# A change to a kernel

A Trainium2 kernel in Tile. Each change is traced through the code before it is run; then its result is given, and at the end why.

## The inputs

From the reference program:

~~~python
D_MODEL = 1024
BATCH = 1
SEQ = 512
DEPTH = 2
POOL_WIDTH = D_MODEL // 4
FOURIER_WIDTH = D_MODEL // 4
ATTN_WIDTH = D_MODEL // 2
POOL_WINDOWS = (2, 4, 8, 16)
N_POOL_GROUPS = len(POOL_WINDOWS)
POOL_GROUP_DIM = POOL_WIDTH // N_POOL_GROUPS
N_FOURIER_GROUPS = 4
FOURIER_GROUP_DIM = FOURIER_WIDTH // N_FOURIER_GROUPS
ATTN_HEADS = 4
ATTN_HEAD_DIM = ATTN_WIDTH // (2 * ATTN_HEADS)
ATTN_V_DIM = 2 * ATTN_HEAD_DIM
Q_BLOCK = 128
D_FF = 2816
IN_COLS = POOL_WIDTH + FOURIER_WIDTH + 3 * ATTN_WIDTH
NORM_EPS = 1e-6
N_MIXERS = 2
N_NSA_LAYERS = (DEPTH + 1) // 2
N_HGRN_LAYERS = DEPTH // 2
NSA_HEADS = 16
NSA_KV_GROUPS = 4
NSA_GROUP_SIZE = NSA_HEADS // NSA_KV_GROUPS
NSA_HEAD_DIM = D_MODEL // NSA_HEADS
NSA_Q_DIM = NSA_HEADS * NSA_HEAD_DIM
NSA_KV_DIM = NSA_KV_GROUPS * NSA_HEAD_DIM
NSA_IN_DIM = NSA_Q_DIM + 6 * NSA_KV_DIM + 3 * NSA_HEADS
CMP_BLOCK = 32
CMP_STRIDE = 16
SEL_BLOCK = 64
N_SELECT = 8
WINDOW = 512
Q_BLOCK_2 = 32
FORCED_SCORE = 1.0e4
def setup_inputs(seed=0):
    out = dict(first_inputs(seed))
    for name, value in second_inputs(seed + 1).items():
        if name != "x":
            out[name + "_2"] = value
    return out
def setup_inputs(seed=0):
    import zlib
    import numpy as np
    out = dict(_drawn_inputs(seed))
    spreads = {}
    factors = {'ada_b_2': 3.345,
     'norm_g_2': 4.691,
     'nsa_q_gain_2': 8.0,
     'nsa_k_gain_2': 8.0,
     'nsa_cmp_pe_2': 8.0,
     'hgrn_lower_bounds_2': 8.0,
     'hgrn_out_gain_2': 8.0}
    for name, (base, spread) in spreads.items():
        noise = np.random.default_rng([zlib.crc32(name.encode()), seed]).standard_normal(out[name].shape)
        drawn = base * np.exp(spread * noise) if base else spread * noise
        out[name] = jnp.asarray(drawn.astype(out[name].dtype))
    for name, factor in factors.items():
        out[name] = (out[name] * factor).astype(out[name].dtype)
    return out
~~~

## The kernel

This version passes the check below. Parts that the changes do not touch are left out, as marked.

~~~python
import math
from contextlib import ExitStack
import numpy as np
import concourse.bass as bass
import concourse.tile as tile
from concourse import mybir
from concourse.masks import make_identity
F32 = mybir.dt.float32
F32R = mybir.dt.float32r
I32 = mybir.dt.int32
AF = mybir.ActivationFunctionType
OP = mybir.AluOpType
AX = mybir.AxisListType
PSUM = bass.MemoryType.PSUM
P = 128
T = 512
D = 1024
KD = D // P
FF = 2816
EPS = 1e-6
DEPTH = 2
NB2 = 24
MRAW = 7
def constants():
# ... lines 25 to 30 left out
    for g in range(2):
        s = slice(64 * g, 64 * g + 64)
        ccs[0, s, s] = np.cos(ang64) * norm
        ccs[1, s, s] = -np.sin(ang64) * norm
    inv = np.zeros((2, P, T))
    for g, w in enumerate((2, 4, 8, 16)):
        left = w // 2
        right = w - 1 - left
        cnt = np.minimum(n + right + 1, T) - np.maximum(n - left, 0)
        inv[g // 2, 64 * (g % 2):64 * (g % 2) + 64] = (1.0 / cnt)[None]
    y = np.arange(7 * P)
    dist = -np.abs(np.arange(P)[:, None] - (y[None, :] - 3 * P))
    z = np.arange(5 * P)
    d = z - (P - 1)
# ... lines 45 to 59 left out
    out = {
        "k_tri": t[:, None] < t[None],
        "k_e128": np.tile(P * np.arange(32), (P, 1)),
        "k_tok": np.concatenate([tok, tok + T], 1) - 2047,
        "k_iota": np.tile(n, (P, 1)),
        "k_lvl": np.tile(np.stack(sm, 1), (4, 1, 1)),
# ... lines 66 to 68 left out
        "k_dft64": ccs,
        "k_inv": inv,
        "k_dist": dist,
    }
    return {k: np.ascontiguousarray(v, dtype=np.float32) for k, v in out.items()}
class Net:
    def __init__(self, tc, ctx, a):
        self.tc, self.nc, self.a = tc, tc.nc, a
        self.ctx = ctx
        self.sb = ctx.enter_context(tc.tile_pool(name="sb", bufs=1))
        self.ps = ctx.enter_context(tc.tile_pool(name="ps", bufs=1, space=PSUM))
        self.dram = ctx.enter_context(tc.tile_pool(name="dram", bufs=1, space=bass.MemoryType.DRAM))
        self.n = 0
        self.raw = {}
        self.routers, self.mods, self.yd, self.ahead = {}, {}, [], False
    def t(self, tag, shape=(P, T), dt=F32, bufs=1, pool=None):
        self.n += 1
        return (pool or self.sb).tile(list(shape), dt, tag=tag, name=f"{tag}_{self.n}", bufs=bufs)
    def p(self, tag, shape=(P, T)):
        self.n += 1
        bufs = {"mm": 3, "at": 3, "tr": 1, "ms": 1}[tag]
        return self.ps.tile(list(shape), F32, tag=tag, name=f"{tag}_{self.n}", bufs=bufs)
    def setup(self):
# ... lines 92 to 111 left out
        for l in range(DEPTH):
            for name in ("ffn1_norm", "mix_norm", "ffn2_norm"):
                put((name, l), a[name][l])
            put(("pool_scale", l), a["pool_scale"][l])
            put(("attn_head_norm", l), a["attn_head_norm"][l])
        put("final_norm", a["final_norm"])
# ... lines 118 to 135 left out
        t, at, _ = self.stacks[-1]
# ... lines 137 to 145 left out
    def flush(self):
        nc = self.nc
        t = self.stacks[-1][0]
        pt = self.p("ms")
        nc.tensor.transpose(pt[:, :P], t, self.ident)
        c = self.t(f"cols{len(self.stacks)}", (P, P))
        nc.vector.tensor_copy(c, pt[:, :P])
        self.stacks[-1][2] = c
    def col(self, name, k=0, n=1):
        i, at = self.col_at[name]
        return self.stacks[i][2][:, at + k:at + k + n]
    def rawtile(self, key, ap, kt, cols):
        if key not in self.raw:
            t = self.t("raw", (P, 2048), bufs=3)
            v = t[:, :kt * cols].rearrange("p (k n) -> p k n", k=kt)
            self.nc.sync.dma_start(v, ap.rearrange("(k p) n -> p k n", p=P))
            self.raw[key] = v
        return self.raw[key]
    def split(self, src, kt, cols):
        nc = self.nc
        hi = self.t("hi", (P, 1024), F32R, bufs=3)[:, :kt * cols].rearrange("p (k n) -> p k n", k=kt)
        lo = self.t("lo", (P, 1024), F32R, bufs=3)[:, :kt * cols].rearrange("p (k n) -> p k n", k=kt)
        nc.scalar.activation(hi, src, AF.Copy)
        nc.vector.tensor_tensor(lo, src, hi, op=OP.subtract)
        return hi, lo
    def wcols(self, name, w, c0, k0=0, kt=KD):
        u = c0 // 256 * 256
        n = min(256, w.shape[1] - u)
        r = self.rawtile((name, u, k0), w[k0 * P:(k0 + kt) * P, u:u + n], kt, n)
        m = min(P, w.shape[1] - c0)
        return self.split(r[:, :, c0 - u:c0 - u + m], kt, m)
    def mm3(self, out, lhs, rhs, first=True, last=True):
        nc = self.nc
        n = len(lhs)
        for k in range(n):
            (lh, ll), (rh, rl) = lhs[k], rhs[k]
            nc.tensor.matmul(out, lh, rh, start=first and k == 0, stop=False)
            nc.tensor.matmul(out, lh, rl, start=False, stop=False)
            nc.tensor.matmul(out, ll, rh, start=False, stop=last and k == n - 1)
    def lin_t(self, out, w, xs, first=True, last=True):
        hi, lo = w
        n = hi.shape[1]
        self.mm3(out, [(hi[:, k, :], lo[:, k, :]) for k in range(n)], xs, first, last)
    def stack(self, f, tag, bufs, pool, scale=None):
        nc = self.nc
        d = self.t("dup", (P, 544), bufs=2)[:, :T]
        for j in range(2):
            nc.sync.dma_start(d[64 * j:64 * j + 64, :], f)
        q = self.t(tag, dt=F32R, bufs=bufs, pool=pool)
        nc.scalar.activation(q, d, AF.Copy)
        nc.gpsimd.tensor_tensor(q[64:, :], d[64:, :], q[64:, :], op=OP.subtract)
        return q
# ... lines 198 to 201 left out
        at = 0
# ... lines 203 to 212 left out
    def score(self, out, q, ks, c, last=True):
        for x in range(2):
            self.nc.tensor.matmul(out, q, ks[x][:, c], start=x == 0, stop=last and x == 1)
    def rsqrt(self, out, src, tag, shape):
        nc = self.nc
        v = self.t(tag + "v", shape, bufs=2)
        h = self.t(tag + "h", shape, bufs=2)
        nc.vector.tensor_scalar(v, src, EPS, None, op0=OP.add)
        nc.vector.tensor_scalar(h.bitcast(I32), v.bitcast(I32), 1, None, op0=OP.arith_shift_right)
        nc.vector.tensor_scalar(out.bitcast(I32), h.bitcast(I32), -1, 0x5F3759DF, op0=OP.mult, op1=OP.add)
        for _ in range(3):
            nc.vector.tensor_tensor(h, out, out, op=OP.mult)
            nc.vector.scalar_tensor_tensor(h, h, -0.5, v, op0=OP.mult, op1=OP.mult)
            nc.vector.scalar_tensor_tensor(out, h, 1.5, out, op0=OP.add, op1=OP.mult)
    def rms_col(self, acc, weight):
        nc = self.nc
        pv = self.p("ms")
        for i in range(4):
            nc.tensor.matmul(pv[:, i:i + 1], acc[:, i * P:i * P + P], weight, start=True, stop=True)
        y = self.t("rcol", (P, 4), bufs=3)
        self.rsqrt(y, pv[:, :4], "rs", (P, 4))
        return y
    def rms_row(self, y, copy=True):
        nc = self.nc
        dg = self.t("tmp", bufs=6)
        for i in range(4):
            nc.vector.tensor_scalar(dg[:, i * P:i * P + P], self.ident, y[:, i:i + 1], None, op0=OP.mult)
        pb = self.p("ms")
        nc.tensor.matmul(pb, self.ones, dg, start=True, stop=True)
        if not copy:
            return pb
        rb = self.t("rb", bufs=2)
        nc.vector.tensor_copy(rb, pb)
        return rb
    def rms(self, acc, weight):
        y = self.rms_col(acc, weight)
        return self.rms_row(y), y
    def parts(self, src, scale, tag, bufs):
        nc = self.nc
        hi = self.t(tag + "h", src.shape, F32R, bufs=bufs)
        lo = self.t(tag + "l", src.shape, F32R, bufs=bufs)
        if scale is None:
            nc.scalar.activation(hi, src, AF.Copy)
            nc.vector.tensor_tensor(lo, src, hi, op=OP.subtract)
        else:
            nc.scalar.activation(hi, src, AF.Copy, scale=scale)
            nc.vector.scalar_tensor_tensor(lo, src, scale, hi, op0=OP.mult, op1=OP.subtract)
        return hi, lo
    def sumsq(self):
        return self.sumsqs((None,))[0]
    def sumsqs(self, gains):
        nc = self.nc
        accs = [None] * len(gains)
        for k in range(KD):
            for j, gain in enumerate(gains):
                s = self.t("tmp", bufs=6)
                nc.scalar.activation(s, self.xT[:, k, :], AF.Square, scale=1.0 if gain is None else self.col(gain, k))
                if accs[j] is None:
                    accs[j] = s
                else:
                    m = self.t("tmp", bufs=6)
                    nc.vector.tensor_tensor(m, accs[j], s, op=OP.add)
                    accs[j] = m
        return accs
    def enter(self, gain):
        xs = [self.parts(self.xT[:, k, :], self.col(gain, k), "x", 8) for k in range(KD)]
        rb, rc = self.rms(self.sumsq(), self.omean)
        return xs, rb, rc
    def load_x(self, x):
        nc = self.nc
        self.xT = self.t("xT", (P, KD, T))
        for i in range(4):
            r = self.t("raw", (P, 2048), bufs=3)[:, :D]
            nc.sync.dma_start(r, x[i * P:i * P + P, :])
            for h in range(2):
                pt = self.p("mm")
                for k in range(4):
                    c = (4 * h + k) * P
                    nc.tensor.transpose(pt[:, k * P:k * P + P], r[:, c:c + P], self.ident)
                nc.vector.tensor_copy(self.xT[:, 4 * h:4 * h + 4, i * P:i * P + P],
                                      pt.rearrange("p (k t) -> p k t", k=4))
    def store_x(self, out):
        nc = self.nc
        for i in range(4):
            r = self.t("raw", (P, 2048), bufs=3)[:, :D]
            for h in range(2):
                pt = self.p("mm")
                for k in range(4):
                    nc.tensor.transpose(pt[:, k * P:k * P + P], self.xT[:, 4 * h + k, i * P:i * P + P], self.ident)
                nc.vector.tensor_copy(r[:, h * T:h * T + T], pt)
            nc.sync.dma_start(out[i * P:i * P + P, :], r)
    def ffn(self, l, name, mod=None):
        nc, a = self.nc, self.a
        wg, wu, wd = (a[f"{name}_w_{s}"][l] for s in ("gate", "up", "down"))
        with self.tc.tile_pool(name=f"{name}{l}", bufs=1) as pool:
            bg = iter(())
            if mod is not None:
                bg = self.modulation(*mod, pool)
            xs, rb, _ = self.enter((f"{name}_norm", l))
            for c0, c1 in ((0, 6), (6, 12), (12, 18), (18, 22)):
                acts = []
                for f in range(c0, c1):
                    pg = self.p("mm")
                    self.lin_t(pg, self.wcols((name, l, "g"), wg, f * P), xs)
                    pu = self.p("mm")
                    self.lin_t(pu, self.wcols((name, l, "u"), wu, f * P), xs)
                    g = self.t("g", bufs=2, pool=pool)
                    nc.vector.tensor_tensor(g, pg, rb, op=OP.mult)
                    s = self.t("s", bufs=2, pool=pool)
                    nc.scalar.activation(s, g, AF.Silu)
                    u = self.t("u", bufs=2, pool=pool)
                    nc.vector.tensor_tensor(u, pu, rb, op=OP.mult)
                    nc.vector.tensor_tensor(u, s, u, op=OP.mult)
                    hi = self.t("ah", dt=F32R, bufs=8, pool=pool)
                    lo = self.t("al", dt=F32R, bufs=8, pool=pool)
                    nc.scalar.activation(hi, u, AF.Copy)
                    nc.vector.tensor_tensor(lo, u, hi, op=OP.subtract)
                    acts.append((hi, lo))
                    next(bg, None)
                for d in range(KD):
                    next(bg, None)
                    pd = self.p("mm")
                    self.lin_t(pd, self.wcols((name, l, "d"), wd, d * P, c0, c1 - c0), acts)
                    nc.vector.scalar_tensor_tensor(self.xT[:, d, :], pd, 0.5, self.xT[:, d, :],
                                                   op0=OP.mult, op1=OP.add)
            for _ in bg:
                pass
    def lam(self, l, lam_init):
        nc, a = self.nc, self.a
        v = self.t("tmp", bufs=6)[:, :256].rearrange("p (i d) -> p i d", i=4)
        for i, s in enumerate(("lam_q1", "lam_k1", "lam_q2", "lam_k2")):
            src = a[s][l]
            nc.sync.dma_start(v[:, i, :], bass.AP(src.tensor, src.offset, [[0, P], [1, 64]]))
        e = self.t("lame", (P, 2), bufs=1)
        j = self.t("tmp", bufs=6)[:, :64]
        for i in range(2):
            nc.vector.tensor_tensor_reduce(j, v[:, 2 * i, :], v[:, 2 * i + 1, :], 1.0, 0.0, OP.mult, OP.add,
                                           accum_out=e[:, i:i + 1])
        nc.scalar.activation(e, e, AF.Exp)
        n = self.t("lam", (P, 1), bufs=2)
        nc.vector.tensor_tensor(n, e[:, 1:2], e[:, 0:1], op=OP.subtract)
        nc.vector.tensor_scalar(n, n, -lam_init, None, op0=OP.add)
        return n
    def mixer(self, l):
        nc, a = self.nc, self.a
        w = a["w_in"][l]
        lam_init = 0.8 - 0.6 * math.exp(-0.3 * l)
        with self.tc.tile_pool(name=f"mix{l}", bufs=1) as pool:
            xs, rb, rc = self.enter(("mix_norm", l))
            nlam = self.lam(l, lam_init)
            dist = self.t("dist", (P, 7 * P), dt=F32R, pool=pool)
            dr = self.t("raw", (P, 2048), bufs=3)[:, :7 * P]
            nc.sync.dma_start(dr, a["k_dist"])
            nc.scalar.activation(dist, dr, AF.Copy)
            ys = [None] * 8
            v = self.t("v", (P, 4, T), pool=pool)
            heads = []
            for h in range(4):
                qk = []
                for s, c0, sc in (("q", 512, 0.125), ("k", 1024, 1.0)):
                    pt = self.p("mm")
                    self.lin_t(pt, self.wcols(("w_in", l), w, c0 + h * P), xs)
                    f = self.t("tmp", bufs=6)
                    nc.vector.scalar_tensor_tensor(f, pt, sc, rb, op0=OP.mult, op1=OP.mult)
                    for j in range(2):
                        r = slice(64 * j, 64 * j + 64)
                        if s == "q":
                            qk.append(self.stack(f[r], "qs", 4, pool))
                        else:
                            qk.append(self.double([f[r]], "kd", 4, pool))
                heads.append(qk)
                if h == 1:
                    for c in range(2):
                        self.mix_tok(("v", l, c), w, 1536 + 256 * c, xs, rc, v[:, :, 256 * c:256 * c + 256])
                if h >= 1:
                    self.diff_head(l, h - 1, heads[h - 1], dist, nlam, pool, v, ys, lam_init)
            self.diff_head(l, 3, heads[3], dist, nlam, pool, v, ys, lam_init)
            f = self.t("f", (P, 4, 256), pool=pool)
            self.mix_tok(("f", l), w, 256, xs, rc, f)
            self.fourier(l, f, pool, ys)
            self.pool_mix(l, w, xs, rb, pool, ys)
            wo = a["w_out"][l]
            for d in range(KD):
                pd = self.p("mm")
                self.lin_t(pd, self.wcols(("w_out", l), wo, d * P), ys)
                nc.vector.tensor_tensor(self.xT[:, d, :], pd, self.xT[:, d, :], op=OP.add)
    def mix_tok(self, key, w, c0, xs, rc, out, scale=1.0):
        nc = self.nc
        n = 256
        r = self.rawtile(key, w[:, c0:c0 + n], KD, n)
        wp = []
        for k in range(0, KD, 4):
            hi, lo = self.split(r[:, k:k + 4, :], 4, n)
            wp += [(hi[:, j, :], lo[:, j, :]) for j in range(4)]
        for i in range(4):
            pt = self.p("mm")
            lhs = [(h[:, i * P:i * P + P], o[:, i * P:i * P + P]) for h, o in xs]
            self.mm3(pt[:, :n], lhs, wp)
            nc.scalar.activation(out[:, i, :], pt[:, :n], AF.Copy, scale=scale if rc is None else rc[:, i:i + 1])
    def diff_head(self, l, h, qk, dist, nlam, pool, v, ys, lam_init):
        nc = self.nc
        slope = 2.0 ** (-8.0 * (h + 1) / 4)
        sid = self.t("sid", (P, P), dt=F32R, bufs=2, pool=pool)
        nc.scalar.activation(sid, self.ident, AF.Copy, scale=slope)
        at = self.t("attnT", (P, 4, T), bufs=1, pool=pool)
        for i in range(4):
            qs = slice(i * P, i * P + P)
            st = self.t("st", (P, 6), bufs=3, pool=pool)
            pr = []
            for j in range(2):
                s = self.p("at")
                self.score(s, qk[j][:, qs], qk[2 + j], slice(0, T), False)
                nc.tensor.matmul(s, sid, dist[:, (3 - i) * P:(3 - i) * P + T], start=False, stop=True)
                nc.vector.tensor_reduce(st[:, j:j + 1], s, axis=AX.X, op=OP.max, negate=True)
                e = self.t("e", bufs=4, pool=pool)
                nc.scalar.activation(e, s, AF.Exp, bias=st[:, j:j + 1], accum_out=st[:, 2 + j:3 + j])
                pr.append(e)
            nc.vector.reciprocal(st[:, 4:6], st[:, 2:4])
            nc.vector.tensor_tensor(st[:, 5:6], st[:, 5:6], nlam, op=OP.mult)
            nc.vector.tensor_scalar(pr[1], pr[1], st[:, 5:6], None, op0=OP.mult)
            nc.vector.scalar_tensor_tensor(pr[0], pr[0], st[:, 4:5], pr[1], op0=OP.mult, op1=OP.add)
            pt = self.p("tr")
            for k in range(4):
                nc.tensor.transpose(pt[:, k * P:k * P + P], pr[0][:, k * P:k * P + P], self.ident)
            nc.scalar.activation(at[:, :, qs], pt.rearrange("p (k t) -> p k t", k=4), AF.Copy)
        po = self.p("ms")
        for k in range(4):
            nc.tensor.matmul(po, v[:, k, h * P:h * P + P], at[:, k, :], start=k == 0, stop=k == 3)
        o = self.t("tmp", bufs=6)
        nc.scalar.activation(o, po, AF.Copy)
        sq = self.t("tmp", bufs=6)
        nc.scalar.activation(sq, o, AF.Square)
        rb = self.rms_row(self.rms_col(sq, self.ohead), False)
        g = self.t("hg", (P, 1), bufs=2, pool=pool)
        nc.vector.tensor_scalar(g, self.col(("attn_head_norm", l), h), 1.0 - lam_init, None, op0=OP.mult)
        nc.vector.scalar_tensor_tensor(o, o, g, rb, op0=OP.mult, op1=OP.mult)
        ys[4 + h] = self.parts(o, None, "x", 8)
    def fourier(self, l, f, pool, ys):
        nc, a = self.nc, self.a
        cs = self.t("ccs", (P, 2, P), pool=pool)
        nc.sync.dma_start(cs, a["k_dft64"].rearrange("s p n -> p s n"))
        fw = self.t("fw", (P, 2, 256), pool=pool)
        nc.sync.dma_start(fw, a["fourier_w"][l].rearrange("(k p) n -> p k n", p=P))
        tabs = []
        for s in range(2):
            r = self.t("raw", (P, 2048), bufs=3).rearrange("p (k n) -> p k n", k=4)
            nc.sync.dma_start(r, a["k_dft"][s].rearrange("(k p) n -> p k n", p=P))
            tabs.append(r)
        yt = []
        for c in range(2):
            py = self.p("ms")
            for s in range(2):
                pa = self.p("mm")
                for k in range(4):
                    nc.tensor.matmul(pa, f[:, k, c * P:c * P + P], tabs[s][:, k, :], start=k == 0, stop=k == 3)
                m = self.t("tmp", bufs=6)
                nc.scalar.activation(m, pa, AF.Copy)
                nc.tensor.matmul(py, cs[:, s, :], m, start=s == 0, stop=s == 1)
            y = self.t("tmp", bufs=6)
            nc.scalar.activation(y, py, AF.Copy)
            yt.append(y)
        for c in range(2):
            po = self.p("ms")
            for k in range(2):
                nc.tensor.matmul(po, fw[:, k, c * P:c * P + P], yt[k], start=k == 0, stop=k == 1)
            ys[2 + c] = self.parts(po, None, "x", 8)
    def pool_mix(self, l, w, xs, rb, pool, ys):
        nc, a = self.nc, self.a
        B = 8
        for c in range(2):
            bd = self.t("pw", (P, P), bufs=2, pool=pool)
            nc.vector.memset(bd, 0.0)
            for g in range(2):
                s = slice(64 * g, 64 * g + 64)
                nc.sync.dma_start(bd[s, s], a["pool_w"][l, 2 * c + g])
            inv = self.t("raw", (P, 2048), bufs=3)[:, :T]
            nc.sync.dma_start(inv, a["k_inv"][c])
            pt = self.p("mm")
            self.lin_t(pt, self.wcols(("w_in", l), w, c * P), xs)
            av = self.t("pa", (P, T + 2 * B), bufs=1, pool=pool)
            b = self.t("pb", (P, T + 2 * B), bufs=1, pool=pool)
            d = self.t("pd", (P, T + 2 * B), bufs=1, pool=pool)
            nc.vector.memset(av, 0.0)
            nc.vector.memset(b, 0.0)
            nc.vector.memset(d, 0.0)
            nc.vector.tensor_tensor(av[:, B:B + T], pt, rb, op=OP.mult)
            def add(o, i, r, dl, dr, e):
                lo, n = B - e, T + 2 * e
                nc.vector.tensor_tensor(o[r, lo:lo + n], i[r, lo + dl:lo + dl + n], i[r, lo + dr:lo + dr + n], op=OP.add)
            al, up = slice(0, P), slice(64, P)
            add(b, av, al, -1, 0, 7)
            if c == 0:
                add(d, b, up, -1, 1, 0)
                res = ((b, slice(0, 64)), (d, up))
            else:
                add(d, b, al, -1, 1, 6)
                add(b, d, al, -2, 2, 4)
                add(d, b, up, -4, 4, 0)
                res = ((b, slice(0, 64)), (d, up))
            m = self.t("tmp", bufs=6)
            for src, r in res:
                nc.vector.tensor_tensor(m[r, :], src[r, B:B + T], inv[r, :], op=OP.mult)
            nc.vector.tensor_tensor(m, m, av[:, B:B + T], op=OP.subtract)
            po = self.p("ms")
            nc.tensor.matmul(po, bd, m, start=True, stop=True)
            ys[c] = self.parts(po, self.col(("pool_scale", l), c), "x", 8)
    def final(self):
        nc = self.nc
        rb, _ = self.rms(self.sumsq(), self.omean)
        for k in range(KD):
            nc.vector.scalar_tensor_tensor(self.xT[:, k, :], self.xT[:, k, :], self.col("final_norm", k), rb,
                                           op0=OP.mult, op1=OP.mult)
    def final_enter(self, l, s):
        nc = self.nc
        m = self.mods[l, s]
        g = self.t("fgain", (P, KD))
        nc.vector.tensor_tensor(g, m[:, 24:32], self.col("final_norm", 0, KD), op=OP.mult)
        pv = self.p("ms")
        for j, acc in enumerate(self.sumsqs((None, "final_norm"))):
            for i in range(4):
                nc.tensor.matmul(pv[:, 4 * j + i:4 * j + i + 1], acc[:, i * P:i * P + P], self.omean, start=True, stop=True)
        y, z = (self.t("rcol", (P, 4), bufs=3) for _ in range(2))
        v = self.t("fms", (P, 4))
        self.rsqrt(y, pv[:, :4], "rs", (P, 4))
        nc.vector.tensor_tensor(v, pv[:, 4:8], y, op=OP.mult)
        nc.vector.tensor_tensor(v, v, y, op=OP.mult)
        self.rsqrt(z, v, "rs", (P, 4))
        nc.vector.tensor_tensor(z, z, y, op=OP.mult)
        rz = self.rms_row(z)
        ry = self.rms_row(y)
        xs = [self.modulate(k, g[:, k:k + 1], rz, m[:, k:k + 1]) for k in range(KD)]
        for k in range(KD):
            nc.vector.scalar_tensor_tensor(self.xT[:, k, :], self.xT[:, k, :], self.col("final_norm", k), ry,
                                           op0=OP.mult, op1=OP.mult)
        return xs
    def modulate(self, k, gain, rb, shift):
        nc = self.nc
        h = self.t("tmp", bufs=6)
        nc.vector.scalar_tensor_tensor(h, self.xT[:, k, :], gain, rb, op0=OP.mult, op1=OP.mult)
        hi = self.t("xh", (P, T), F32R, bufs=8)
        lo = self.t("xl", (P, T), F32R, bufs=8)
        nc.scalar.activation(hi, h, AF.Identity, bias=shift)
        nc.vector.scalar_tensor_tensor(lo, h, shift, hi, op0=OP.add, op1=OP.subtract)
        return hi, lo
    def modulation(self, l, s, pool):
        nc, a = self.nc, self.a
        if not hasattr(self, "cond"):
            self.cond = self.t("cond", (P, KD))
            nc.scalar.activation(self.cond, self.col("c", 0, KD), AF.Silu)
        w = a["ada_w_2"][l, s]
        m = self.t(f"mod{l}{s}", (P, 32))
        self.mods[l, s] = m
        for c in range(3):
            acc = self.t("macc", (P, 1024), bufs=1, pool=pool)
            for k in range(KD):
                r = self.t("araw", (P, 1024), bufs=2, pool=pool)
                nc.sync.dma_start(r, w[k * P:(k + 1) * P, c * 1024:(c + 1) * 1024])
                cd = self.cond[:, k:k + 1]
                if k == 0:
                    nc.vector.tensor_scalar(acc, r, cd, None, op0=OP.mult)
                else:
                    nc.vector.scalar_tensor_tensor(acc, r, cd, acc, op0=OP.mult, op1=OP.add)
                yield
            pm = self.p("ms")
            for k in range(KD):
                nc.tensor.matmul(pm[:, k:k + 1], acc[:, k * P:k * P + P], self.ones[:, :1], start=True, stop=True)
            i = (l * 2 + s) * 24 + 8 * c
            nc.vector.tensor_tensor(m[:, 8 * c:8 * c + 8], pm[:, :8], self.col("ada_b", i, 8), op=OP.add)
            yield
        nc.vector.scalar_tensor_tensor(m[:, 24:32], m[:, 8:16], 1.0, self.col("norm_g", (l * 2 + s) * 8, 8),
                                       op0=OP.add, op1=OP.mult)
    def enter2(self, l, s, rb=None):
        m = self.mods[l, s]
        if rb is None:
            rb, _ = self.rms(self.sumsq(), self.omean)
        return [self.modulate(k, m[:, 24 + k:25 + k], rb, m[:, k:k + 1]) for k in range(KD)]
    def add_gated(self, name, wo, ys, m, l):
        nc = self.nc
        pl = self.p("tr") if l in self.routers else None
        for d in range(KD):
            pd = self.p("mm")
            self.lin_t(pd, self.wcols((name,), wo, d * P), ys)
            if d and pl is not None:
                self.logits(pl, l, d - 1)
            nc.vector.scalar_tensor_tensor(self.xT[:, d, :], pd, m[:, 16 + d:17 + d], self.xT[:, d, :],
                                           op0=OP.mult, op1=OP.add)
        return pl
    def logits(self, pl, l, k):
        for i in range(4):
            self.nc.tensor.matmul(pl[:, 20 * i:20 * i + 20], self.xT[:, k, i * P:i * P + P], self.routers[l][0][:, k, :],
                                  start=k == 0 and i == 0, stop=k == KD - 1 and i == 3)
    def bias_line(self):
        nc, a = self.nc, self.a
        hot = self.t("raw", (P, 2048), bufs=3)[:33, :5 * P]
        nc.sync.dma_start(hot, a["k_hot"])
        rel = self.t("rel", (33, 16))
        nc.vector.memset(rel, 1.0)
        nc.sync.dma_start(rel[:32, :], a["rel_bias_2"])
        line = self.t("raw", (P, 2048), bufs=3)[:16, :5 * P]
        for c0, n in ((0, T), (T, P)):
            pt = self.p("ms")
            nc.tensor.matmul(pt[:16, :n], rel, hot[:, c0:c0 + n], start=True, stop=True)
            nc.vector.tensor_copy(line[:, c0:c0 + n], pt[:16, :n])
        self.line = self.dram.tile([16, 5 * P], F32, name="line_d")
        nc.sync.dma_start(self.line, line)
    def expand(self, y, pool):
        nc = self.nc
        rx = self.t("tmp", bufs=6).rearrange("p (i j d) -> p i j d", i=4, j=2)
        nc.vector.tensor_copy(rx, y.rearrange("p (i j) -> p i j", j=2).unsqueeze(3).to_broadcast([P, 4, 2, 64]))
        pt = self.p("tr")
        for i in range(4):
            nc.tensor.matmul(pt[:, i * P:i * P + P], rx[:, i].rearrange("p j d -> p (j d)"), self.ident,
                             start=True, stop=True)
        return pt
    def half_norm(self, fs, pool):
        nc = self.nc
        pv = self.p("ms")
        n = 8 * len(fs)
        for c, f in enumerate(fs):
            sq = self.t("tmp", bufs=6)
            nc.scalar.activation(sq, f, AF.Square)
            for i in range(4):
                nc.tensor.matmul(pv[:, 8 * c + 2 * i:8 * c + 2 * i + 2], sq[:, i * P:i * P + P], self.ohalf,
                                 start=True, stop=True)
        y = self.t("hn", (P, n), bufs=2, pool=pool)
        self.rsqrt(y, pv[:, :n], "hn", (P, n))
        return [y[:, 8 * c:8 * c + 8] for c in range(len(fs))]
    def nsa(self, xs):
        nc, a = self.nc, self.a
        m = self.mods[0, 0]
        w = a["nsa_w_in_2"][0]
        key = ("nsa_in",)
        ys = []
        with self.tc.tile_pool(name="nsa", bufs=1) as pool:
            kf = []
            for c0 in (1536, 2048):
                for c in range(2):
                    pt = self.p("mm")
                    self.lin_t(pt, self.wcols(key, w, c0 + c * P), xs)
                    f = self.t("kf", bufs=4, pool=pool)
                    nc.scalar.activation(f, pt, AF.Copy)
                    kf.append(f)
            for c, y in enumerate(self.half_norm(kf, pool)):
                rb = self.expand(y, pool)
                nc.vector.scalar_tensor_tensor(kf[c], kf[c], self.col("ks_gain" if c < 2 else "kw_gain"), rb,
                                               op0=OP.mult, op1=OP.mult)
            with self.tc.tile_pool(name="cmp", bufs=1) as cpool:
                kch, vc = self.compress(w, xs, pool, cpool)
            if (0, 1) in self.mods:
                self.router(0)
            vs = self.t("vs", (P, 4, 256), pool=pool)
            vw = self.t("vw", (P, 4, 256), pool=pool)
            self.mix_tok(("nsa", "vs"), w, 1792, xs, None, vs)
            self.mix_tok(("nsa", "vw"), w, 2304, xs, None, vw)
            pt = self.p("mm")
            self.lin_t(pt[:48, :], self.wcols(key, w, 2560), xs)
            gl = self.t("tmp", bufs=6)
            nc.scalar.activation(gl[:48, :], pt[:48, :], AF.Copy)
# ... lines 671 to 675 left out
            qg = self.t("qg", (P, 1), pool=pool)
            nc.vector.tensor_scalar(qg, self.col("q_gain"), 0.125, None, op0=OP.mult)
            qf = []
            for g in range(4):
                qs = []
                for c in range(2):
                    pt = self.p("mm")
                    self.lin_t(pt, self.wcols(key, w, (2 * g + c) * P), xs)
                    f = self.t("qf", bufs=8, pool=pool)
                    nc.scalar.activation(f, pt, AF.Copy)
# ... lines 686 to 690 left out
            with self.tc.tile_pool(name="att", bufs=1) as apool:
                self.fill(apool)
                for g in range(4):
# ... lines 694 to 696 left out
                    for t in range(2 * g, 2 * g + 2):
                        q = [self.stack(qf[t][64 * j:64 * j + 64], "qs", 4, apool) for j in range(2)]
                        self.nsa_pair(t, q, ks, kw, vs, vw, vc, gates, pool, apool, ys)
            ys = [self.parts(o, None, "x", 8) for o in ys]
        return self.add_gated("nsa_out", a["nsa_w_out_2"][0], ys, m, 0)
    def compress(self, w, xs, pool, cpool):
        nc, a = self.nc, self.a
        out = []
        for s in range(2):
            k2 = self.t("k2", (P, 4, T), bufs=1, pool=cpool)
            for c in range(2):
                pt = self.p("mm")
                self.lin_t(pt, self.wcols(("nsa_in",), w, 1024 + 256 * s + c * P), xs)
                f = self.t("tmp", bufs=6)
                nc.scalar.activation(f, pt, AF.Copy)
# ... lines 712 to 724 left out
            for i in range(16):
                nc.tensor.matmul(pp[:64, :1], w1[:, i, :], self.col("pe", 16 * s + i), start=i == 0, stop=i == 15)
            b = self.t("cb", (64, 1), bufs=2, pool=pool)
            nc.vector.tensor_copy(b, pp[:64, :1])
            act = self.t("tmp", bufs=6)[:64, :124]
            nc.scalar.activation(act, pc[:64, :124], AF.Silu, bias=b)
            if s == 0:
# ... lines 732 to 743 left out
                nc.vector.scalar_tensor_tensor(kn[:, :, :31], kc.rearrange("p (g n) -> p g n", g=4),
                                               self.col("kc_gain")[:64], y.rearrange("p (g n) -> p g n", g=4),
                                               op0=OP.mult, op1=OP.mult)
                out.append(kn)
# ... lines 748 to 754 left out
        return out
    def nsa_pair(self, t, q, ks, kw, vs, vw, vc, gates, qpool, pool, ys):
        nc = self.nc
        g = t // 2
        toep = []
        self.turn = 2 * t
        for j in range(2):
# ... lines 762 to 764 left out
            toep.append(b)
        po = self.p("tr")
        for i in range(4):
            n, ncmp = (i + 1) * P, 8 * (i + 1) - 1
# ... lines 769 to 823 left out
            for j in range(2):
                nc.tensor.matmul(po[64 * j:64 * j + 64, cs], vc[:ncmp, g, :], tc_[:ncmp, j * P:j * P + P],
                                 start=True, stop=False)
            for b0 in range(0, len(blocks), 4):
# ... lines 828 to 835 left out
                for x, (j, src, v) in enumerate(blocks[b0:b0 + 4]):
                    nc.tensor.matmul(po[64 * j:64 * j + 64, cs], v, tb[:, x * P:x * P + P], start=False,
                                     stop=b0 + x >= len(blocks) - 2)
        o = self.t("qf", bufs=8, pool=qpool)
        nc.scalar.activation(o, po, AF.Copy)
        ys.append(o)
    def hgrn_ahead(self):
        w = self.a["hgrn_w_in_2"][0]
        self.rawtile((("hgrn_in",), 1024, 0), w[:, 1024:1280], KD, 256)
        self.rawtile((("hgrn_in",), 0, 0), w[:, 0:256], KD, 256)
        self.rawtile(("hgrn", "v", 0), w[:, 2048:2304], KD, 256)
        self.ahead = self.wcols(("hgrn_in",), w, 1024), self.wcols(("hgrn_in",), w, 0)
    def hgrn(self, rb=None):
# ... lines 849 to 851 left out
        key = ("hgrn_in",)
        ys = []
        with self.tc.tile_pool(name="hgrn", bufs=1) as pool:
            xs = self.enter2(1, 0, rb)
            df = self.t("lbd", (P, 8), pool=pool)
            nc.vector.tensor_tensor(df, self.col("bounds", 8, 8), self.col("bounds", 0, 8), op=OP.subtract)
            lb = self.t("lb", (P, 8), pool=pool)
            nc.scalar.activation(lb, df, AF.Sigmoid, scale=-1.0)
            hl = self.t("hl", (P, 2, 8), pool=pool)
            for j, c in enumerate((0.5, -0.5)):
                nc.vector.tensor_scalar(hl[:, j, :], lb, 1.0 - 2.0 ** -24, c, op0=OP.min, op1=OP.mult)
            og = self.t("og", (P, 1), pool=pool)
            nc.vector.tensor_scalar(og, self.col("out_gain"), 0.5, None, op0=OP.mult)
            lvl = self.t("lvl", (P, 6, 32), pool=pool)
            nc.sync.dma_start(lvl, a["k_lvl"])
# ... lines 867 to 873 left out
            def proj(c0, first=None):
                pt = self.p("mm")
                self.lin_t(pt, first or self.wcols(key, w, c0), xs)
                th = self.t("tmp", bufs=6)
                nc.scalar.activation(th, pt, AF.Tanh, scale=0.5)
                return pt, th
            first, self.ahead = self.ahead or (None, None), False
            for p in range(4):
                ks, qs = [], []
                f = self.t("f", (P, 2, T), bufs=1, pool=pool)
                for h in (2 * p, 2 * p + 1):
                    _, th = proj(1024 + h * P, None if h else first[0])
                    k = self.t("k", bufs=4, pool=pool)
                    nc.scalar.activation(k, th, AF.Identity, scale=hl[:, 1, h:h + 1], bias=hl[:, 0, h:h + 1])
                    ks.append(k)
                    nc.scalar.activation(f[:, h % 2, :], k, AF.Copy, scale=-1.0, bias=1.0)
                lf = self.t("lf", (P, 2, T), bufs=1, pool=pool)
                nc.scalar.activation(lf, f, AF.Ln)
# ... lines 892 to 896 left out
                v = self.t("v", (P, 4, 256), bufs=2, pool=pool)
                self.mix_tok(("hgrn", "v", 2 * p), w, 2048 + 2 * p * P, xs, None, v, 0.5)
                for j in range(2):
                    h = 2 * p + j
                    cum = self.t("cum", bufs=3, pool=pool)
                    nc.vector.tensor_tensor_scan(cum, scan, lf[:, j, :], 0.0, op0=OP.mult, op1=OP.add)
                    if h == 1 and (1, 1) in self.mods:
                        self.router(1)
                    ys.append(self.hgrn_head(qs[j], ks[j], f[:, j, :], cum, v[:, :, j * P:j * P + P], ats[j], lvl, og, pool))
                for j in range(2):
                    h = 2 * p + j
                    pt, th = proj(3072 + h * P)
                    nc.vector.scalar_tensor_tensor(th, th, 1.0, pt, op0=OP.add, op1=OP.mult)
                    nc.vector.tensor_tensor(ys[h], ys[h], th, op=OP.mult)
            ys = [self.parts(y, None, "x", 8) for y in ys]
        return self.add_gated("hgrn_out", a["hgrn_w_out_2"][0], ys, m, 1)
    def hgrn_head(self, q, k, f, cum, v, at, lvl, og, pool):
        nc = self.nc
        ad = self.t("ad", (P, 4, 32), bufs=2, pool=pool)
        nc.gpsimd.memset(ad, 0.0)
        def mask(i, pg):
            nc.vector.copy_predicated(ad, lvl[:, i:i + 1, :].to_broadcast([P, 4, 32]).bitcast(I32),
                                      pg[:, :P].rearrange("p (c t) -> p c t", c=4))
        def small(pg, lhs, rhs):
            for x in range(16):
                r = slice(32 * x, 32 * x + 32)
                nc.tensor.matmul(pg[32 * (x % 4):32 * (x % 4) + 32, 32 * (x // 4):32 * (x // 4) + 32],
                                 lhs[:, r], rhs[:, r], start=True, stop=True)
# ... lines 925 to 932 left out
        for i, b in enumerate((64, 32, 16, 8, 4, 2)):
            n = T // (2 * b)
            shape = [P, n, b]
            def half(t, j):
                return t.rearrange("p (n h b) -> p n h b", h=2, b=b)[:, :, j, :]
            cm = cum.rearrange("p (n c) -> p n c", c=2 * b)[:, :, b - 1:b]
            e = self.t("lv", bufs=4, pool=pool)
            if b == 64:
                neg = self.t("neg", (P, 4), bufs=2, pool=pool)
                nc.vector.tensor_scalar(neg, cm.rearrange("p n c -> p (n c)"), -1.0, None, op0=OP.mult)
                for c in range(4):
                    nc.scalar.activation(half(e, 0)[:, c], half(cum, 0)[:, c], AF.Exp, scale=-1.0, bias=cm[:, c])
                    nc.scalar.activation(half(e, 1)[:, c], half(cum, 1)[:, c], AF.Exp, bias=neg[:, c:c + 1])
            else:
# ... lines 947 to 980 left out
        for c in range(3):
            cs = slice(c * P, c * P + P)
            nc.scalar.activation(lk[:, cs], cum[:, cs], AF.Exp, scale=-1.0, bias=cum[:, c * P + P - 1:c * P + P])
        nc.vector.tensor_tensor(lk[:, :3 * P], k[:, :3 * P], lk[:, :3 * P], op=OP.mult)
        pk = self.p("at")
# ... lines 986 to 988 left out
        nc.scalar.activation(kt, pk[:, :3 * P], AF.Copy)
        po = self.p("tr")
        st = None
        for c in range(4):
            cs = slice(c * P, c * P + P)
            nc.tensor.matmul(po[:, cs], v[:, c, :], at[:, c, :], start=True, stop=c == 0)
            if c:
                nc.tensor.matmul(po[:, cs], st, qi[:, cs], start=False, stop=True)
            if c < 3:
                pu = self.p("ms")
# ... lines 999 to 1005 left out
        o = self.t("y", bufs=8, pool=pool)
        nc.scalar.activation(o, po, AF.Copy)
        sq = self.t("tmp", bufs=6)
        nc.scalar.activation(sq, o, AF.Square)
        rb = self.rms_row(self.rms_col(sq, self.ohead), False)
        nc.vector.scalar_tensor_tensor(o, o, og, rb, op0=OP.mult, op1=OP.mult)
        return o
    def fill(self, pool):
        nc = self.nc
        self.yd = [self.dram.tile([2 * T, D], F32, name=f"yd{l}") for l in range(DEPTH)]
        z = self.t("zero", (P, D), pool=pool)
        nc.gpsimd.memset(z, 0.0)
        for y in self.yd:
            for i in range(8):
                nc.sync.dma_start(y[i * P:(i + 1) * P, :], z)
# ... lines 1021 to 1036 left out
    def first_max(self, x, m, pool, out):
        v = self.nc.vector
        e, c = (self.t(n, (P, 4, 4), bufs=2, pool=pool) for n in ("fme", "fmc"))
        v.tensor_tensor(e, x, m.unsqueeze(2).to_broadcast([P, 4, 4]), op=OP.is_equal)
        v.tensor_tensor_scan(c.rearrange("p i e -> p (i e)"), self.seg, e.rearrange("p i e -> p (i e)"), 0.0,
                             op0=OP.mult, op1=OP.add)
        v.scalar_tensor_tensor(out, c, 1.0, e, op0=OP.is_equal, op1=OP.mult)
# ... lines 1044 to 1046 left out
        def t(name, *shape):
            return self.t(name, (P,) + shape, bufs=1, pool=pool)
# ... lines 1049 to 1089 left out
        v.tensor_scalar(nb, cnt, float(P), None, op0=OP.is_gt)
# ... lines 1091 to 1097 left out
        slot, s, spk = t("slot", 4, 16), t("slots", 8), t("spk", 2, 4, 16)
        v.scalar_tensor_tensor(slot, rank3, float(P), x.unsqueeze(1).to_broadcast([P, 4, 16]), op0=OP.is_ge, op1=OP.mult)
        v.tensor_tensor(slot, slot, rank3, op=OP.add)
        v.tensor_tensor(slot, slot, e128[:, :16].unsqueeze(1).to_broadcast([P, 4, 16]), op=OP.add)
        v.tensor_tensor(spk, hots, slot.unsqueeze(1).to_broadcast([P, 2, 4, 16]), op=OP.mult)
        v.tensor_reduce(s, spk.rearrange("p k i e -> p (k i) e"), axis=AX.X, op=OP.add)
        si = self.t("si", (P, 2, 8), I32, bufs=1, pool=pool)
        pb = t("pb", 2, 8)
# ... lines 1106 to 1150 left out
        of = t("of", 8)
# ... lines 1152 to 1162 left out
    def moe(self, l, pl):
# ... lines 1164 to 1167 left out
        with self.tc.tile_pool(name=f"moe{l}", bufs=1) as pool:
# ... lines 1169 to 1185 left out
            hd = self.dram.tile([T, D], F32, name=f"hd{l}")
            yd = self.yd[l]
            for i in range(4):
                ht = self.t("ye", (P, D), bufs=2, pool=pool)
                for x in range(2):
                    pt = self.p("mm")
                    for k in range(4):
                        c = 4 * x + k
                        nc.tensor.matmul(pt[:, k * P:k * P + P], self.xT[:, c, i * P:i * P + P], dg[:, c * P:c * P + P],
                                         start=True, stop=True)
                    nc.scalar.activation(ht[:, x * T:x * T + T], pt, AF.Copy, scale=y[:, i:i + 1])
                nc.gpsimd.tensor_tensor(ht, ht, sr, op=OP.add)
                nc.sync.dma_start(hd[i * P:i * P + P, :], ht)
# ... lines 1199 to 1229 left out
    def more(self, j, oi, ti, tf, ws, iota, xe, hd, w, m, pool):
        nc = self.nc
        ci = self.t("oci", (P, 1), I32, pool=pool)
        nc.vector.tensor_copy(ci, ti[:, bass.ds(j + 16, 1)])
        cf = self.t("ocf", (P, 2), pool=pool)
        nc.vector.tensor_copy(cf[:, 0:1], tf[:, bass.ds(j + 16, 1)])
        nc.vector.tensor_copy(cf[:, 1:2], ws[:, bass.ds(j + 16, 1)])
        ec = self.t("oe", (1, 1), I32, pool=pool)
        nc.vector.tensor_copy(ec, oi[0:1, bass.ds(j, 1)])
        e = nc.values_load(ec[0:1, 0:1], engines=[mybir.EngineType.SP], min_val=0, max_val=15)
        ye = self.expert(xe, ci, cf[:, 1:2], hd, [x[bass.ds(e, 1)].rearrange("e k n -> (e k) n") for x in w], pool, True)
        self.add_rows(ye, cf[:, 0:1], iota, m)
# ... lines 1242 to 1254 left out
    def mraw(self, pool):
        x = self.turn
        self.turn += 1
        return self.t("raw", (P, 2048), bufs=3) if x % (3 + MRAW) < 3 and not self.ahead else self.t("mraw", (P, 2048), bufs=MRAW, pool=pool)
    def mpiece(self, w, k0, c0, pool):
        t = self.mraw(pool).rearrange("p (k n) -> p k n", k=4)
        self.nc.sync.dma_start(t, w[k0 * P:(k0 + 4) * P, c0:c0 + T].rearrange("(k p) n -> p k n", p=P))
        return t
    def mparts(self, w, k0, c0, pool):
        nc = self.nc
        r = self.mpiece(w, k0, c0, pool)
        out = []
        if not self.ahead:
            hi, lo = (self.t(n, (P, 1024), F32R, bufs=3).rearrange("p (k n) -> p k n", k=2) for n in ("hi", "lo"))
            nc.scalar.activation(hi, r[:, :2, :], AF.Copy)
            nc.vector.tensor_tensor(lo, r[:, :2, :], hi, op=OP.subtract)
            out = [(hi[:, z, :], lo[:, z, :]) for z in range(2)]
        return out + [self.parts(r[:, z, :], None, "x", 8) for z in range(len(out), 4)]
    def expert(self, xe, tcol, scale, hd, ws, pool, parts=False):
        nc = self.nc
        w1, w3, w2 = ws
# ... lines 1276 to 1290 left out
        for w in (w1, w3):
            po = self.p("mm")
            for k0 in (0, 4):
                wp = self.mparts(w, k0, 0, pool)
                self.mm3(po, xp[k0:k0 + 4], wp, k0 == 0, k0 == 4)
            ph.append(po)
        s = self.t("tmp", bufs=6)
        nc.scalar.activation(s, ph[0], AF.Silu)
# ... lines 1299 to 1306 left out
        ap = [(hi[:, k * P:k * P + P], lo[:, k * P:k * P + P]) for k in range(4)]
        ye = self.t("ye", (P, D), bufs=2, pool=pool) if not parts else [self.t(n, (P, 1024), F32R, bufs=3) for n in ("hi", "lo")]
        for c in range(2):
            po = self.p("mm")
            self.mm3(po, ap, self.mparts(w2, 0, c * T, pool))
            if not parts:
                nc.scalar.activation(ye[:, c * T:c * T + T], po, AF.Copy, scale=scale)
            else:
                cs = slice(c * T, c * T + T)
                nc.scalar.activation(ye[0][:, cs], po, AF.Copy, scale=scale)
                nc.vector.scalar_tensor_tensor(ye[1][:, cs], po, scale, ye[0][:, cs], op0=OP.mult, op1=OP.subtract)
        return ye
ALL = ("ffn1_0", "mix_0", "ffn2_0", "ffn1_1", "mix_1", "ffn2_1", "final", "nsa_0", "moe_0", "hgrn_1", "moe_1")
def body(ctx, tc, a, out, stages=ALL):
# ... lines 1321 to 1325 left out
    if len(ffns) < len(need):
        with tc.tile_pool(name="mod", bufs=1) as pool:
# ... lines 1328 to 1331 left out
    rb = None
    for s in stages:
# ... lines 1334 to 1349 left out
        else:
# ... lines 1351 to 1355 left out
            if not net.yd:
                with tc.tile_pool(name="zero", bufs=1) as pool:
# ... lines 1358 to 1360 left out
def kernel(**inputs):
# ... lines 1362 to 1368 left out
    for k, v in given.items():
        arrays[f"in_{k}_dram"] = v
        aps[k] = nc.dram_tensor(f"in_{k}_dram", v.shape, mybir.dt.from_np(v.dtype), kind="ExternalInput").ap()
    out = nc.dram_tensor("out_0_dram", (T, D), F32, kind="ExternalOutput").ap()
# ... lines 1373 to 1377 left out
~~~

## The check

Each version is built for the chip and then run in the instruction-level simulator with its race detector on. The run must end, and the outputs must be finite and agree with the reference within bounds. A version can fail by a data race, a semaphore race, a deadlock, NaN or inf, wrong values, a read of memory that it has not written, or a refusal by the build. The simulator fills memory that was never written with NaN and refuses most reads of bytes that still belong to an earlier tile. Tile gives a tile its slot at its first write; tiles of one tag take their slots in the order in which the code first writes them, while other ready work may be reordered; a deadlock over slots is found when the kernel is built.

## Change 1, to the kernel above

~~~diff
--- before.py
+++ after.py
@@ -384,13 +384,15 @@
                 if h == 1:
                     for c in range(2):
                         self.mix_tok(("v", l, c), w, 1536 + 256 * c, xs, rc, v[:, :, 256 * c:256 * c + 256])
+                if h == 2:
+                    self.pool_mix(l, w, xs, rb, pool, ys)
                 if h >= 1:
                     self.diff_head(l, h - 1, heads[h - 1], dist, nlam, pool, v, ys, lam_init)
-            self.diff_head(l, 3, heads[3], dist, nlam, pool, v, ys, lam_init)
             f = self.t("f", (P, 4, 256), pool=pool)
             self.mix_tok(("f", l), w, 256, xs, rc, f)
+            ys[:2] = [self.parts(y, None, "x", 8) for y in ys[:2]]
+            self.diff_head(l, 3, heads[3], dist, nlam, pool, v, ys, lam_init)
             self.fourier(l, f, pool, ys)
-            self.pool_mix(l, w, xs, rb, pool, ys)
             wo = a["w_out"][l]
             for d in range(KD):
                 pd = self.p("mm")
@@ -485,7 +487,7 @@
             for g in range(2):
                 s = slice(64 * g, 64 * g + 64)
                 nc.sync.dma_start(bd[s, s], a["pool_w"][l, 2 * c + g])
-            inv = self.t("raw", (P, 2048), bufs=3)[:, :T]
+            inv = self.t("inv", bufs=2, pool=pool)
             nc.sync.dma_start(inv, a["k_inv"][c])
             pt = self.p("mm")
             self.lin_t(pt, self.wcols(("w_in", l), w, c * P), xs)
@@ -515,7 +517,9 @@
             nc.vector.tensor_tensor(m, m, av[:, B:B + T], op=OP.subtract)
             po = self.p("ms")
             nc.tensor.matmul(po, bd, m, start=True, stop=True)
-            ys[c] = self.parts(po, self.col(("pool_scale", l), c), "x", 8)
+            o = self.t("po", bufs=2, pool=pool)
+            nc.scalar.activation(o, po, AF.Copy, scale=self.col(("pool_scale", l), c))
+            ys[c] = o
     def final(self):
         nc = self.nc
         rb, _ = self.rms(self.sumsq(), self.omean)
~~~

### Trace

1. Hunks, in order.
   - `mixer`: `pool_mix` moves from after `fourier` to iteration h == 2, ahead of `diff_head(1)`.
   - `mixer`: `diff_head(3)` moves behind `mix_tok(("f", l)…)`. Between them `ys[:2]` is split by `parts(y, None, "x", 8)` into tags `xh`/`xl`.
   - `pool_mix`: `inv` leaves tag `raw` (3 slots) for pool tag `inv`, 2 × 2 KiB.
   - `pool_mix`: `ys[c]` becomes plain F32 `o`, tag `po` in the SBUF mixer pool, 2 × 2 KiB, written by ScalarE from PSUM tag `ms`.

2. Tags `xh`/`xl`, 8 slots each. `enter` fills all eight with `xs`. The later first writes now run ys[4], ys[5], ys[6], ys[0], ys[1], ys[7], ys[2], ys[3]: exactly eight more. Each needs one `xs` slot released. The last reader of `xs` is now `mix_tok(("f", l), …)`, since `pool_mix` has already read it. Can that reader be held behind a blocked `parts`? It uses `raw`, `hi`/`lo`, `mm`, `rc` and `f`, none of which a blocked `parts` occupies. Its four trips i = 0..3 finish, and `xs` is freed.

3. Tag `tmp`, 6 slots. Blocked `parts(o, …)` calls keep their `o` in `tmp`. By the end of h = 3 that is heads 0, 1 and 2: three slots. Three remain for `f`, `sq`, `dg` and the `m` of `pool_mix`. At h = 2, `pool_mix` runs with only head 0's `o` held. At h = 3 the projections take one `f` at a time and `diff_head(2)` needs `o`, `sq`, `dg`, which is three beside the two then held. `mix_tok` takes no `tmp`, so the release in step 2 does not depend on this tag. The old order kept four held, so pressure falls.

4. Tag `ms`, one slot. Would `pool_mix`'s `po` be held while waiting for an `x` slot? With `parts(po, …)` at h = 2 it would have been, and `diff_head(1)` needs `ms` too. Now `nc.scalar.activation(o, po, AF.Copy, scale=…)` empties it into tag `po`, whose two slots serve c = 0 and c = 1 with no reuse. `fourier`'s `po` waits on slots that are free after `mix_tok` f, and ys[7] precedes it in both `ms` and `x` order. No cycle.

5. Tag `raw`, 3 slots, with a cache in `self.raw`. First writes: `dr`, 512, 1024, v0, v1, 768, 1280, then u = 0 from `pool_mix` c = 0. Trip c = 1 has c0 = 128, u = 0, a cache hit. Head 3 has q at 896 (u = 768) and k at 1408 (u = 1280), both cached. So 768, 1280 and 0 are live together: exactly three. Had `inv` stayed in `raw`, it would have needed a slot before head 3 read its tiles; `self.t("inv", bufs=2, pool=pool)` removes that. The next raw tile, f's, waits for head 3's splits, which come earlier in the code. The two `fourier` tables then take the slots of 1280 and 0.

6. Tags `hi`/`lo` and `mm`. `diff_head` uses neither (`at`, `tr`, `ms` instead). In `pool_mix` the pt of c = 1 waits in `mm` until `av` (one slot) is freed by c = 0, whose chain needs `tmp` and `ms`, both obtainable. Two `mm` slots remain meanwhile.

7. `rc` in tag `rcol`, 3 slots: it stays live until `mix_tok` f. Each `diff_head` needs one more and drops it after `rms_row`; two slots suffice. `rb` has two slots, and the mixer writes no second one, since `diff_head` passes `False`.

8. Values and legality. Formerly hi = round(po·scale), lo = po·scale − hi. Now o = po·scale in fp32 and the same split follows: the same up to rounding. A per-partition `scale` with Copy is ordinary ScalarE use: the Trainium skill's ScalarE page allows scale as an immediate or a [128,1] operand, and SBUF or PSUM operands. The output is whole [128, 512] F32. `inv` is wholly written by its DMA before `inv[r, :]` is read. `ys[:2]` has two entries, filled at h = 2, and the list keeps length 8. All eight are hi/lo pairs before `w_out`.

9. Space grows by 8 KiB per partition. Visible `sb` tags come to about 116 KiB and the mixer pool to some 60–70 KiB, near 195 KiB with the growth, against about 208 KiB usable by the Trainium skill's SBUF page. `setup` and `double` are partly left out, so no exact total.

10. Weighing: no slot cycle, unwritten read or changed value was found. The riskiest access is head 3's cached `raw` tiles after `pool_mix` takes the third slot, closed by the new `inv` tag. Left-over risk is space. The forecast is a pass.

Verdict before the run: it passes the check (chance of passing: 86 in 100).

### Result

The version passed the check.

## Why change 1 passed

A near version deadlocked:

~~~text
DeadlockException: Deadlock detected!
Tile pa_652_3548 (needed by I-3551, InstMemset from kernel.py::497) is waiting for a slot of tag 'pa' of pool 'mix0' (bufs=1); all of that tag's slots are held by pa_641_3496.
Tile pb_653_3549 (needed by I-3552, InstMemset from kernel.py::498) is waiting for a slot of tag 'pb' of pool 'mix0' (bufs=1); all of that tag's slots are held by pb_642_3497.
Tile pd_654_3550 (needed by I-3553, InstMemset from kernel.py::499) is waiting for a slot of tag 'pd' of pool 'mix0' (bufs=1); all of that tag's slots are held by pd_643_3498.
[cut]
~~~

From that version to this one:

~~~diff
--- before.py
+++ after.py
@@ -488,5 +488,5 @@
                 s = slice(64 * g, 64 * g + 64)
                 nc.sync.dma_start(bd[s, s], a["pool_w"][l, 2 * c + g])
-            inv = self.t("raw", (P, 2048), bufs=3)[:, :T]
+            inv = self.t("inv", bufs=2, pool=pool)
             nc.sync.dma_start(inv, a["k_inv"][c])
             pt = self.p("mm")
~~~

The tightest place is tag `raw`, with three slots. At h == 2 the cached weight tiles u = 768 and u = 1280 are live, because head 3 reads them again at columns 896 and 1408. `pool_mix` then writes u = 0, which takes the third slot. It fits only because `inv = self.t("inv", bufs=2, pool=pool)` keeps the table out of that tag.

In the near version `inv` of c = 0 came first and took the third `raw` slot. Tile u = 0 then had none. `inv` is released only after the window products, which need `av`, which needs `pt`, which needs u = 0. The 768 and 1280 tiles are released only by head 3's splits, and those first-write `hi`/`lo` after the splits of `pool_mix` in the same tags. That closes the cycle.

The message prints the downstream end: `pa_652_3548`, `pb_653_3549` and `pd_654_3550` wait behind `pa_641_3496`, `pb_642_3497` and `pd_643_3498`, likely the c = 1 and c = 0 buffers. The printed part names no `raw` tile, so that link comes from the code and the one-line difference. The deciding rule is in-order first writes of a tag over a fixed number of slots.

On a chip. No chip run of this version is shown, and a pass in the simulator leaves that open.

The trace in hindsight. The forecast was right. Step 5 decided it: three live `raw` tiles, and `inv` moved out. One claim there is false: "The next raw tile, f's, waits for head 3's splits". Tile u = 0 is last read by the split of `pool_mix` c = 1, which precedes head 3's splits, so f's tile can take that slot without them. The follow-on that the tables take "the slots of 1280 and 0" falls with it as a fixed assignment. Step 5 also left unsaid that u = 0, not `inv`, would be the tile without a slot. Step 3's "the release in step 2 does not depend on this tag" is too strong: `mix_tok` f needs an `mm` slot, and the `pt` tiles ahead of it in `mm` drain through `tmp`, head 3's into `f` and that of `pool_mix` c = 1 only after c = 0 has written its `m`; the slots counted in step 3 are enough for that. The result settles the space doubt of step 9, whose sum rested partly on left-out `setup` and `double`, and the slot doubts of steps 2 to 7.

To carry over. When a block moves to where cached tiles of a shared tag are still to be read, count the live slots at its first writes, and check whether the readers that would free one stand behind the block in another tag such as `hi`/`lo`.
